# A change to a kernel

A Trainium2 kernel in raw Bass. Each change is traced through the code before it is run; then its result is given, and at the end why.

## The inputs

From the reference program:

~~~python
D_MODEL = 1024
BATCH = 1
SEQ = 256
DEPTH = 2
GRID_W = 64
CTX_LEN = 256
HEAD_DIM = 64
A_Q_HEADS = 8
A_KV_HEADS = 2
B_HEADS = 4
B_KEY_DIM = 128
B_VAL_DIM = 128
HGRN_CHUNK = 32
C_HEADS = 16
NA_ROWS = 8
NA_COLS = 16
D_FF = 2816
CONV_W = 3
ROPE_THETA = 10000.0
Q_BLOCK = 128
EPS = 1e-6
ATTN_SCALE = HEAD_DIM ** -0.5
HGRN_SCALE = B_KEY_DIM ** -0.5
N_EVEN = (DEPTH + 1) // 2
N_ODD = DEPTH // 2
A_Q_W = A_Q_HEADS * HEAD_DIM
A_KV_W = A_KV_HEADS * HEAD_DIM
B_K_W = B_HEADS * B_KEY_DIM
B_V_W = B_HEADS * B_VAL_DIM
EVEN_IN_W = A_Q_W + 2 * A_KV_W + 3 * B_K_W + 2 * B_V_W
EVEN_SPLITS = (A_Q_W, A_Q_W + A_KV_W, A_Q_W + 2 * A_KV_W, A_Q_W + 2 * A_KV_W + B_K_W,
               A_Q_W + 2 * A_KV_W + 2 * B_K_W, A_Q_W + 2 * A_KV_W + 3 * B_K_W,
               A_Q_W + 2 * A_KV_W + 3 * B_K_W + B_V_W)
EVEN_OUT_W = A_Q_W + B_V_W
C_W = C_HEADS * HEAD_DIM
CHUNK = 64
N_BRANCH = 3
POOL_GROUPS = 4
POOL_GW = 128
POOL_W = POOL_GROUPS * POOL_GW
ML_HEADS = 4
ML_DH = 128
def setup_inputs(seed=0):
    out = dict(first_inputs(seed))
    for name, value in second_inputs(seed + 1).items():
        if name != "x":
            out[name + "_2"] = value
    return out
def setup_inputs(seed=0):
    import zlib
    import numpy as np
    out = dict(_drawn_inputs(seed))
    spreads = {}
    factors = {'even_q_norm': 3.875,
     'even_k_norm': 3.469,
     'odd_rpb': 4.942,
     'ml_b_i_2': 64.0,
     'moe_b_router_2': 6.178,
     'ml_norm_g_2': 3.133}
    for name, (base, spread) in spreads.items():
        noise = np.random.default_rng([zlib.crc32(name.encode()), seed]).standard_normal(out[name].shape)
        drawn = base * np.exp(spread * noise) if base else spread * noise
        out[name] = __import__('jax').numpy.asarray(drawn.astype(out[name].dtype))
    for name, factor in factors.items():
        out[name] = (out[name] * factor).astype(out[name].dtype)
    return out
~~~

## The kernel

This version passes the check below. Parts that the changes do not touch are left out, as marked.

~~~python
import numpy as np
import concourse.bass as bass
from concourse import mybir
from contextlib import ExitStack
P = 128
D, T, TC = 1024, 256, 512
KT = D // P
DEPTH = 2
A_HEADS, A_KV, DH = 8, 2, 64
B_HEADS, DK = 4, 128
C_HEADS = 16
GRID_W, NA_ROWS, NA_COLS = 64, 8, 16
# ... lines 13 to 18 left out
NEG = -1e30
CAP = 96
NSLOT, SLOT = 4, 2048
DOWN_W, EDOWN_W = FT // 2 * P, ET // 2 * P
LEVELS = (0, 1, 2, 4, 8, 16, 32, 64)
# ... lines 24 to 33 left out
def columns(parts):
    at, out = 0, {}
    for name, width in parts:
        out[name] = at
        at += width
# ... lines 39 to 45 stand in the diff
                 + [(f"n{i}_{l}", KT) for l in range(DEPTH) for i in range(4)]
                 + [("q_norm", 1), ("k_norm", 1), ("out_norm", 1)]
# ... lines 48 to 54 left out
def build(nc, dram, out):
    f32, u8, u32 = mybir.dt.float32, mybir.dt.uint8, mybir.dt.uint32
    ALU, ACT, AX = mybir.AluOpType, mybir.ActivationFunctionType, mybir.AxisListType
    base = {}
    units = {}
    at = 0
    for name, n, _ in STAGES:
        base[name], units[name] = at, n
# ... lines 63 to 66 left out
    with ctx:
        def sb(name, shape, dt=f32):
            return ctx.enter_context(nc.sbuf_tensor(name, shape, dt))
        sems = {}
        def S(name):
            if name not in sems:
                sems[name] = ctx.enter_context(nc.semaphore(name))
            return sems[name]
        ring = sb("ring", [P, NSLOT, SLOT])
        X = sb("X", [P, KT, TC])
        H = sb("H", [P, KT, TC])
        Y = sb("Y", [P, KT, TC])
        MIX = sb("MIX", [P, KT, TC])
        PROJ = sb("PROJ", [P, 12288])
        VT = sb("VT", [P, 2560])
        SC = sb("SC", [P, 2048])
        PR = sb("PR", [P, 2, TC])
        PTB = sb("PTB", [P, 2, TC])
# ... lines 85 to 98 stand in the diff
        rt = sb("rt", [P, 2, 72])
        rsel = sb("rsel", [P, 2, 2, N_EXPERTS])
        widx = sb("widx", [P, 2, 8], u32)
# ... lines 102 to 104 left out
        B = [ctx.enter_context(nc.psum_tensor(f"bank{i}", [P, 512], f32)) for i in range(8)]
        def C(name, width):
            return cst[:, CONSTS[name]:CONSTS[name] + width]
        def W(name, width):
            return par[:, PARAMS[name]:PARAMS[name] + width]
        ident, mean_d, mean_dk, mean_dh = C("ident", P), C("mean_d", P), C("mean_dk", P), C("mean_dh", P)
        ones = C("ones", P)
        eps = C("eps", 1)
        nsel = C("nsel", 12)
        def flat(ap):
            return ap.rearrange("p a b -> p (a b)")
        slot_full = [S(f"slot{i}_full") for i in range(NSLOT)]
        unit_done = S("unit_done")
        lin_free = S("lin_free")
# ... lines 119 to 125 left out
        tile_base, tb = {}, 0
# ... lines 127 to 139 left out
        def proj0(i):
            return PROJ[:, i * TC:(i + 1) * TC]
# ... lines 142 to 145 left out
        BI = VT[:, 512:2560].rearrange("p (k n) -> p k n", n=512)
# ... lines 147 to 150 left out
        ATT, ATT_OUT = [], []
# ... lines 152 to 176 left out
        att_of = [[u for u in range(len(ATT)) if ATT[u][0] == l] for l in range(4)]
# ... lines 178 to 185 left out
        def fox_bias(h, qt):
            return X[:, h, T:TC] if qt else MIX[:, h // 2, T + (h % 2) * P:T + (h % 2 + 1) * P]
# ... lines 188 to 194 stand in the diff
        def mod_bank(n):
            return B[4 + 2 * (n % 2) if n < MOD_A else 4][:, 0:2 * P]
# ... lines 197 to 212 left out
        def mix_ml(h):
            return MIX[:, h, 0:T]
        def mix_fox(h):
# ... lines 216 to 232 stand in the diff
        WD = flat(Y[0:N_EXPERTS, 0:4, :])
        HTOK = flat(MIX[:, 0:4, :]).rearrange("p (j d) -> p j d", d=D)
        XG = flat(MIX[:, 4:6, :])[:, 0:KT * CAP].rearrange("p (k n) -> p k n", n=CAP)
# ... lines 236 to 238 left out
        SELW = Y[:, 5, 0:2 * CAP].rearrange("p (j n) -> p j n", n=CAP)
# ... lines 240 to 246 left out
        def _(sp):
            sp.dma_start(fst[:, :], dram["first"]).then_inc(S("first_in"), 16)
# ... lines 249 to 263 left out
            for name, n, w in STAGES:
                src = dram[name]
# ... lines 266 to 292 left out
        def _(pe):
# ... lines 294 to 441 left out
            def gqa_step(i):
                if i < 6:
# ... lines 444 to 446 left out
                    pe.matmul(B[4 + 2 * (i % 2)][:, 0:TC], mean_dh, MIX[:, i, :], start=True, stop=True).then_inc(S("gqa_ms"), 1)
                if i >= 1:
                    pe.wait_ge(S("gqa_n"), i)
                    if i >= 3:
# ... lines 451 to 499 stand in the diff
                    for k in range(KT):
                        if lo == 0:
# ... lines 502 to 510 left out
            def mlstm(l):
# ... lines 512 to 530 left out
                def sums(h):
                    pe.wait_ge(S("ml_p"), ML_HEADS * l + h + 1)
                    if h >= 2:
                        pe.wait_ge(S("ml_h"), ML_HEADS * l + h - 1)
                    b = ml_bank("nd", h)
                    for col, left in ((0, lambda j: V2[:, j, h * P:(h + 1) * P]), (T, lambda j: ones)):
                        pe.matmul(b[:, col:col + T], left(0), MP[:, h, 0:T], start=True, stop=False)
                        mm = pe.matmul(b[:, col + P:col + T], left(1), MP[:, h, T:T + P], start=False, stop=True)
                    mm.then_inc(S("ml_nd"), 1)
# ... lines 540 to 671 left out
            u0, t0 = base["proj0"], tile_base["proj0"]
# ... lines 673 to 677 left out
                tm_unit(u0 + 11 + j, t0 + 22 + 4 * j, 4)
            pe.wait_ge(S("gqa_rot"), 6)
# ... lines 680 to 687 stand in the diff
            norm(1, TC)
            norm(2, TC)
# ... lines 690 to 737 left out
        def _(act):
# ... lines 739 to 752 left out
            def copy_out(name, tile, unit, dst, src_cols, func=ACT.Copy, scale=1.0):
                act.wait_ge(unit_done, base[name] + unit + 1)
                act.activation(dst, B[(tile_base[name] + tile) % 4][:, 0:src_cols], func, scale=scale).then_inc(lin_free, 1)
# ... lines 756 to 765 left out
            def conv_ffn(l, width):
# ... lines 767 to 769 left out
                def pair(j, it):
                    act.wait_ge(unit_done, it * NSLOT + (u0 + j + 1))
                    act.wait_ge(S("ffn_hid"), it * NSLOT + (l * FT + j + 1))
                    for t in range(2):
                        col = lambda w: cw[:, bass.ds(it * (4 * NSLOT) + 4 * (t * FT + j) + w, 1)]
                        mm = act.activation(CONV[:, j % 2, t, 0:width], B[(t0 + 2 * j + t) % 4][:, 0:width], ACT.Identity,
                                            bias=col(3), scale=col(1))
# ... lines 777 to 797 left out
            def attention(l):
                us = att_of[l]
                n0 = us[0]
                def exps(u):
# ... lines 802 to 805 left out
                    src = score_bank(l, u)[:, 0:nk] if l == 0 else biased(l, u, nk)
                    act.activation(prob(l, u)[:, 0:nk], src, ACT.Exp, bias=stat[:, u % 4:u % 4 + 1], scale=1.0 if l == 0 else -1.0,
                                   accum_out=stat[:, 4 + u % 4:5 + u % 4]).then_inc(S("att_exp"), 1)
                def turned(u):
# ... lines 810 to 813 left out
                    act.activation(PTB[:, u % 2, 0:nk], turn_bank(l, u)[:, 0:nk], ACT.Copy).then_inc(S("att_ptc"), 1)
                n, late = len(us) // 2, turn_lag(l)
                for i in range(n + late):
                    if i < n:
                        exps(us[2 * i])
                        exps(us[2 * i + 1])
# ... lines 820 to 826 stand in the diff
                    if i >= late:
# ... lines 828 to 836 left out
            def gqa_step(i):
                if i < 6:
                    act.wait_ge(lin_free, tile_base["proj0"] + i + 1 + 4)
                    act.activation(MIX[:, i, :], proj0(i), ACT.Square).then_inc(S("gqa_sq"), 1)
                if i >= 1:
                    act.wait_ge(S("gqa_ms"), i)
# ... lines 843 to 890 stand in the diff
                step(act.activation(rows[0:12, 1, :], B[5][0:12, T:TC], ACT.Abs, bias=W(f"b_f{l}", 1)[0:12]))
                step(act.activation(rows[0:12, 1, :], rows[0:12, 1, :], ACT.Exp, scale=-1.0))
                act.activation(rows[0:12, 1, :], rows[0:12, 1, :], ACT.Ln, bias=1.0).then_inc(S("ml_ln"), 1)
                act.wait_ge(S("ml_bm"), l + 1)
                act.activation(rows[0:4, 2, :], rows[0:4, 2, :], ACT.Exp, scale=-1.0).then_inc(S("ml_rows"), 1)
            def mlstm(l):
                def weights(h):
                    act.wait_ge(S("ml_w"), ML_HEADS * l + h + 1)
                    act.activation(MW[:, h, :], MW[:, h, :], ACT.Exp).then_inc(S("ml_e"), 1)
                def square(h):
                    act.wait_ge(S("ml_h"), ML_HEADS * l + h + 1)
                    act.activation(MW[:, h, 0:T], MH[:, h, :], ACT.Square).then_inc(S("ml_sq"), 1)
                def rms(h):
                    act.wait_ge(S("ml_ms"), ML_HEADS * l + h + 1)
                    act.activation(MP[:, h, 0:T], ml_bank("bc", h)[:, 0:T], ACT.Sqrt, bias=eps).then_inc(S("ml_rt"), 1)
# ... lines 906 to 933 left out
            act.activation(cs[:, :, 0:2], fst[:, 0:2 * KT].rearrange("p (k s) -> p k s", s=2), ACT.Silu).then_inc(S("cs_ready"), 1)
# ... lines 935 to 941 left out
            act.wait_ge(S("consts_in"), 16)
# ... lines 943 to 960 stand in the diff
            root(1, TC)
# ... lines 962 to 1063 left out
        def _(dve):
# ... lines 1065 to 1107 left out
            def attention(l):
                us = att_of[l]
                def maxima(u):
# ... lines 1111 to 1116 left out
                    else:
# ... lines 1118 to 1121 left out
                        ins = dve.tensor_tensor_reduce(biased(l, u, nk), s, added, -1.0, 3e38, ALU.add, ALU.min, top)
# ... lines 1123 to 1149 left out
            def gqa_prep():
                step(dve.tensor_scalar(qw[:, :], W("q_norm", 1), float(DH) ** -0.5, None, ALU.mult))
                tmp = SC[:, 0:T]
                for i in range(7):
                    if i < 6:
# ... lines 1155 to 1157 left out
                        dve.scalar_tensor_tensor(out=proj0(i), in0=proj0(i), scalar=qw[:, 0:1] if i < 4 else W("k_norm", 1),
                                                 in1=r, op0=ALU.mult, op1=ALU.mult).then_inc(S("gqa_n"), 1)
                    if i >= 1:
                        lat = proj0(i - 1)[:, 0:T]
                        dve.wait_ge(S("gqa_sw"), i)
                        step(dve.tensor_tensor(tmp, B[5 + 2 * ((i - 1) % 2)][:, 0:T], C("sin", T), ALU.mult))
# ... lines 1164 to 1261 stand in the diff
                cw = W(f"conv{l}", 2 * FT * 4)
                seqs = width // T
                def pair(j, it):
                    dve.wait_ge(S("conv_c"), it * NSLOT + (l * FT + j + 1))
                    for w, dst, src in ((0, slice(1, T), slice(0, T - 1)), (2, slice(0, T - 1), slice(1, T))):
                        for t in range(2):
# ... lines 1268 to 1270 left out
                            ins = dve.scalar_tensor_tensor(out=o, in0=u, scalar=col, in1=o, op0=ALU.mult, op1=ALU.add)
                        if w == 0:
                            ins.then_inc(S("conv_l"), 1)
                            dve.wait_ge(S("conv_l"), it * NSLOT + (l * FT + j + 1))
                    ins.then_inc(S("conv_d"), 1)
# ... lines 1276 to 1281 left out
            def causal_conv(l):
                w = W(f"ml_conv{l}", 32)
                for i in range(8):
                    dve.wait_ge(S("ml_c"), 8 * l + i + 1)
                    u = B[(tile_base[f"tproj{l}"] + 4 + i) % 4]
                    for s in range(1, 4):
                        o = P2[:, 4 + i, s:T]
                        ins = dve.scalar_tensor_tensor(out=o, in0=u[:, 0:T - s], scalar=w[:, 4 * i + 3 - s:4 * i + 4 - s], in1=o,
# ... lines 1290 to 1293 left out
            def gate_rows(l):
                dve.wait_ge(S("ml_ln"), l + 1)
                z, soft, bsum, a, m = (rows[0:12, 2, :], rows[0:12, 1, :], rows[0:12, 3, :], rows[0:4, 4, :], rows[0:4, 5, :])
# ... lines 1297 to 1306 left out
                    dve.tensor_tensor(fox_bias(h, 0), s[:, 0:P], C("causal_add", 2 * P)[:, P:], ALU.add)
                    dve.tensor_tensor(fox_bias(h, 1), s[:, 0:T], C("causal_add", 2 * P), ALU.add).then_inc(S("fox_dm"), 1)
# ... lines 1309 to 1319 left out
                def products(h):
                    dve.wait_ge(S("ml_e"), ML_HEADS * l + h + 1)
                    dve.tensor_tensor(MW[:, h, 0:P], MW[:, h, 0:P], C("causal_mul", P), ALU.mult)
                    step(dve.tensor_tensor(MW[:, h, T:T + P], MW[:, h, T:T + P], C("causal_mul", P), ALU.mult))
                    dve.wait_ge(S("ml_s"), ML_HEADS * l + h + 1)
                    dve.scalar_tensor_tensor(out=MP[:, h, :], in0=ml_bank("s", h)[:, 0:T + P], scalar=float(DK) ** -0.5, in1=MW[:, h, :],
                                             op0=ALU.mult, op1=ALU.mult).then_inc(S("ml_p"), 1)
# ... lines 1327 to 1394 left out
            def router():
                dve.wait_ge(S("rt_mm"), 1)
                for j in range(2):
# ... lines 1398 to 1402 left out
                    dve.tensor_tensor(r[:, 18:19], r[:, 9:10], r[:, 8:9], ALU.subtract).then_inc(S("rt_d"), 1)
                for j in range(2):
# ... lines 1405 to 1414 left out
                    dve.tensor_tensor(r[:, 48:56], r[:, 32:40], r[:, 40:48], ALU.add).then_inc(S("rt_w"), 1)
                dve.wait_ge(S("rt_t"), 1)
                step(dve.tensor_copy(wrow[:, :], B[6][0:N_EXPERTS, 0:T]))
# ... lines 1418 to 1426 stand in the diff
            mod_factors(0, 0, 1)
            modulate(0, 0, TC)
            gqa_prep()
# ... lines 1430 to 1437 stand in the diff
            conv_ffn(0, TC)
            gate(3, 3, TC)
# ... lines 1440 to 1470 left out
            def select(slot, weight):
                for j in range(2):
                    dve.tensor_scalar(SEL[:, j, :], C("iota", CAP), rt[:, j, slot], None, ALU.is_equal)
                    ins = dve.tensor_scalar(SELW[:, j, :], C("iota", CAP), rt[:, j, slot], rt[:, j, weight], ALU.is_equal, ALU.mult)
# ... lines 1475 to 1500 left out
        def _(pool):
# ... lines 1502 to 1506 left out
            def conv_ffn(l, width):
                t0 = tile_base[f"up{l}"]
                def pair(j, it):
                    pool.wait_ge(lin_free, it * (2 * NSLOT) + (t0 + 2 * j + 2 + 4))
                    pool.tensor_tensor(PROJ[:, bass.ds(it * (NSLOT * width) + j * width, width)], CONV[:, j % 2, 0, 0:width],
                                       CONV[:, j % 2, 1, 0:width], ALU.mult).then_inc(S("ffn_hid"), 1)
# ... lines 1513 to 1518 left out
            def window_means(l):
                pool.wait_ge(lin_free, tile_base[f"tproj{l}"] + 4 + 4)
                for g, w in enumerate(POOL_WINDOWS):
                    src, s, n = P2[:, g, :], 1, 0
                    while s < w:
                        dst = PSC[:, n % 2, :]
                        pool.tensor_copy(dst[:, 0:s], src[:, 0:s])
                        step(pool.tensor_tensor(dst[:, s:T], src[:, s:T], src[:, 0:T - s], ALU.add))
                        src, s, n = dst, 2 * s, n + 1
                    step(pool.tensor_tensor(PSC[:, 2, :], src, C("rcount", 4 * T)[:, g * T:(g + 1) * T], ALU.mult))
# ... lines 1529 to 1537 stand in the diff
            for v in range(2, 2 * C_HEADS):
                if v >= 4:
                    pool.wait_ge(S("att_m"), att_of[1][0] + v - 3)
                pool.dma_start(bias_slot(v), dram["bias"][v]).then_inc(S(f"bias{v % 4}_in"), 16)
# ... lines 1542 to 1547 left out
def constants():
    c = np.zeros((P, CONSTS["_end"]), np.float32)
    def put(name, a):
        c[0:a.shape[0], CONSTS[name]:CONSTS[name] + a.shape[1]] = a
# ... lines 1552 to 1564 left out
    freq = np.float32(10000.0) ** (-np.arange(n_freq, dtype=np.float32) / np.float32(n_freq))
    ang = np.concatenate([(t // GRID_W)[None, :].astype(np.float32) * freq[:, None],
# ... lines 1567 to 1573 stand in the diff
    put("rcount", np.broadcast_to(np.concatenate([1.0 / np.minimum(t + 1, w) for w in POOL_WINDOWS])[None, :], (P, 4 * T)))
# ... lines 1575 to 1589 stand in the diff
    out = {}
    def tiles(w, n=2 * P):
        k, cols = w.shape
        return np.ascontiguousarray(w.reshape(k // P, P, cols // n, n).transpose(2, 1, 0, 3)).reshape(cols // n, P, -1)
    def paired(a, b):
        k, cols = a.shape
# ... lines 1596 to 1599 left out
    def down(w):
        k, cols = w.shape
        h = k // P // 2
        return np.ascontiguousarray(w.reshape(2, h, P, cols // P, P).transpose(3, 0, 2, 1, 4)).reshape(2 * cols // P, P, h * P)
    w = f["even_w_in"][0]
# ... lines 1605 to 1611 stand in the diff
    out["mod_a"], out["mod_b"] = mods[0:MOD_A], mods[MOD_A:]
    for l in range(DEPTH):
# ... lines 1614 to 1631 left out
    def put(name, a):
        p[0:a.shape[0], PARAMS[name]:PARAMS[name] + a.shape[1]] = a
    def cols(v):
        return v.reshape(-1, P).T
    first = np.zeros((P, FIRST["_end"]), np.float32)
# ... lines 1637 to 1670 left out
    bias = np.full((C_HEADS, T, T), NEG, np.float32)
# ... lines 1672 to 1681 left out
    dram = {n: nc.dram_tensor("in_" + n, a.shape, mybir.dt.from_np(a.dtype), kind="ExternalInput").ap() for n, a in arrays.items()}
# ... lines 1683 to 1687 left out
~~~

## The check

Each version is built for the chip and then run in the instruction-level simulator with its race detector on. The run must end, and the outputs must be finite and agree with the reference within bounds. A version can fail by a data race, a semaphore race, a deadlock, NaN or inf, wrong values, a read of memory that it has not written, or a refusal by the build. The simulator fills memory that was never written with NaN and refuses most reads of bytes that still belong to an earlier tile.

## Change 1, to the kernel above

~~~diff
--- before.py
+++ after.py
@@ -39,7 +39,7 @@
     out["_end"] = at
     return out
 CONSTS = columns([("ident", P), ("mean_d", P), ("mean_dk", P), ("mean_dh", P), ("ones", P), ("swap", P),
-                  ("cos", T), ("sin", T), ("reset", TC), ("causal_add", 2 * P), ("causal_mul", P), ("nsel", 12),
+                  ("cos", T), ("sin", T), ("causal_add", 2 * P), ("causal_mul", P), ("nsel", 12),
                   ("rcount", 4 * T), ("ones_row", T), ("iota", CAP), ("eps", 1)])
 FIRST = columns([("c", KT * 2), ("sel", 2)])
 PARAMS = columns([(f"b_mod{l}", 48) for l in range(DEPTH)]
@@ -85,14 +85,14 @@
         RT = sb("RT", [P, TC])
         cst = sb("cst", [P, CONSTS["_end"]])
         par = sb("par", [P, PARAMS["_end"]])
-        lmask = sb("lmask", [P, 2 * len(LEVELS) * P], u8)
+        lmask = sb("lmask", [P, 6 * 32], u8)
         MOD = sb("MOD", [P, DEPTH, 48, 2])
         AB = sb("AB", [P, 4, KT, 2])
         fst = sb("fst", [P, FIRST["_end"]])
         cs = MIX[:, 6, 0:32 * KT].rearrange("p (k c) -> p k c", c=32)
         stat = sb("stat", [P, 16])
-        DEC = sb("DEC", [P, 16])
-        ST = sb("ST", [P, B_HEADS, P])
+        DEC = sb("DEC", [P, 2, B_HEADS, 4])
+        SCB = sb("SCB", [P, 4 * B_HEADS, 32])
         rows = sb("rows", [16, 6, T])
         qw = sb("qw", [P, 1])
         acol = sb("acol", [P, 2, ML_HEADS])
@@ -188,7 +188,7 @@
         def prob(l, u):
             if u % 4 < 2:
                 return PR[:, u % 4, :]
-            return H[:, 2 + u % 4, :] if l == 0 else Y[:, u % 4 - 2, :]
+            return MIX[:, 2 + u % 4, :] if l == 0 else Y[:, u % 4 - 2, :]
         def biased(l, u, nk):
             return SC[:, (u % 4) * TC:(u % 4) * TC + nk] if l == 1 else H[:, 4 + u % 4, T:T + nk]
         MROW = MIX[:, 7, :].rearrange("p (s t) -> p s t", s=2)
@@ -216,17 +216,30 @@
             return MIX[:, 4 + h, T:TC]
         def mix_pool(g):
             return MIX[:, 4 + g, 0:T]
-        HK = Y[:, 0:4, :]
-        HB = Y[:, 4:8, :]
-        HX = [H[:, 0:4, :], H[:, 4:8, :], MIX[:, 4:8, :]]
-        HSOFT = [HX[0], PROJ[:, 0:4 * TC].rearrange("p (h t) -> p h t", t=TC)]
+        HA = [H[:, 4:8, :], H[:, 0:4, :]]
+        HC = [Y[:, 0:4, :], Y[:, 4:8, :]]
         GRT = [RT[:, :], SC[:, TC:2 * TC]]
-        HKT = HB
         SCv = SC[:, :].rearrange("p (h t) -> p h t", t=TC)
         HQ = PROJ[:, 6 * TC:10 * TC].rearrange("p (h t) -> p h t", t=TC)
-        HZ = [PROJ[:, (10 + 4 * d) * TC:(14 + 4 * d) * TC].rearrange("p (h t) -> p h t", t=TC) for d in range(2)]
+        HZ = [PROJ[:, (14 - 4 * d) * TC:(18 - 4 * d) * TC].rearrange("p (h t) -> p h t", t=TC) for d in range(2)]
         HG = PROJ[:, 18 * TC:22 * TC].rearrange("p (h t) -> p h t", t=TC)
         ORDER = [(2, 3, 0, 1), (3, 2, 1, 0)]
+        HST = flat(Y[:, 0:6, :]).rearrange("p (n v) -> p n v", v=P)
+        HALF = B_HEADS * TC
+        def crossed(buf, at, width, m):
+            return bass.AP(buf, at, [[KT * TC, P], [2 * m, width // (2 * m)], [HALF + m, 2], [1, m]])
+        def later(ap, d, m):
+            return ap.rearrange("p (n s m) -> p n s m", s=2, m=m)[:, :, 1 - d, :]
+        def block_decay(h, m, for_queries):
+            if for_queries:
+                at, step = 10 * TC + 2 * m - 1, HALF - m
+            else:
+                at, step = 14 * TC + 2 * m - 1, -HALF - m
+            return bass.AP(PROJ, at + h * TC, [[24 * TC, P], [2 * m, TC // (2 * m)], [step, 2], [0, m]])
+        def hg_tail_bank(n):
+            return B[(0, 1, 6, 7)[n % 4]]
+        def carried(d, h):
+            return HZ[d][:, h, 0:3 * P].rearrange("p (c t) -> p c t", t=P)
         CONV = SC[:, :].rearrange("p (b s t) -> p b s t", b=2, s=2)
         def hid(width):
             return lambda i: PROJ[:, bass.ds(i * width, width)] if not isinstance(i, int) else PROJ[:, i * width:(i + 1) * width]
@@ -451,49 +464,98 @@
                         pe.wait_ge(S("gqa_rot"), i - 2)
                     pe.matmul(B[5 + 2 * ((i - 1) % 2)][:, 0:T], C("swap", P), proj0(i - 1)[:, 0:T], start=True, stop=True)\
                       .then_inc(S("gqa_sw"), 1)
-            def hgrn(d):
-                nl = len(LEVELS)
-                for i in range(nl):
-                    if i == 0:
-                        pe.wait_ge(S("hg_k"), d + 1)
-                        pe.wait_ge(S("hg_q"), 1)
-                    else:
-                        pe.wait_ge(S("hg_x"), d * (nl - 1) + i)
-                    for h in range(B_HEADS):
-                        n = d * nl * B_HEADS + i * B_HEADS + h
-                        if i > 0:
-                            pe.wait_ge(S("hg_cp"), n - B_HEADS + 1)
-                        for c in range(4):
-                            cols = slice(c * P, (c + 1) * P)
-                            a, b = (HK[:, h, cols], HQ[:, h, cols]) if i == 0 else (HX[i % 3][:, h, cols],) * 2
-                            mm = pe.matmul(B[h][:, cols], a, b, start=True, stop=True)
-                        mm.then_inc(S("hg_mm"), 1)
+            def hgrn_near(i):
                 for h in range(B_HEADS):
-                    pe.wait_ge(S("hg_cp"), (d * nl + nl - 1) * B_HEADS + h + 1)
+                    if i >= 2:
+                        pe.wait_ge(S("hg_x"), (i - 2) * B_HEADS + h + 1)
+                    elif i == 1:
+                        pe.wait_ge(S("hg_a"), 2 * h + 2)
+                    if i >= 2 and h == 0:
+                        pe.wait_ge(S("hg_cp"), i - 1)
                     for c in range(4):
-                        pe.matmul(B[4 + h][:, c * P:(c + 1) * P], BI[:, c, h * P:(h + 1) * P], SCv[:, h, c * P:(c + 1) * P],
-                                  start=d == 0 and c == 0, stop=False, skip_group_check=True)
-                pe.wait_ge(S("hg_kt"), d + 1)
+                        for d in range(2):
+                            for b in range(4):
+                                at = c * P + 32 * b
+                                out = B[i % 2][32 * b:32 * b + 32, (4 * h + c) * 32:(4 * h + c + 1) * 32]
+                                if i == 0:
+                                    mm = pe.matmul(out, HC[d][:, h, at:at + 32], HQ[:, h, at:at + 32], start=d == 0, stop=d == 1)
+                                else:
+                                    mm = pe.matmul(later(out, d, LEVELS[i]), HC[d][:, h, at:at + 32],
+                                                   later(HA[d][:, h, at:at + 32], d, LEVELS[i]), start=True, stop=True)
+                    mm.then_inc(S("hg_mm"), 1)
+            def hgrn_far(i):
                 for h in range(B_HEADS):
+                    pe.wait_ge(S("hg_x"), (i - 2) * B_HEADS + h + 1)
                     for c in range(4):
-                        mm = pe.transpose(B[h][:, c * P:(c + 1) * P], HX[1][:, h, c * P:(c + 1) * P], ident)
-                    mm.then_inc(S("hg_ktt"), 1)
-                for i, c in enumerate(ORDER[d]):
-                    for h in range(B_HEADS):
-                        if i > 0:
-                            pe.wait_ge(S("hg_s"), d * 3 * B_HEADS + (i - 1) * B_HEADS + h + 1)
-                            mm = pe.matmul(B[4 + h][:, c * P:(c + 1) * P], ST[:, h, :], HX[0][:, h, c * P:(c + 1) * P],
-                                           start=False, stop=d == 1 and i == 3, skip_group_check=True)
-                        if i < 3:
-                            pe.wait_ge(S("hg_ktc"), d * B_HEADS + h + 1)
-                            mm = pe.matmul(B[h][:, 0:P], HKT[:, h, c * P:(c + 1) * P], BI[:, c, h * P:(h + 1) * P],
-                                           start=True, stop=True)
-                            mm.then_inc(S("hg_u"), 1)
-                mm.then_inc(S("hg_done"), 1)
+                        at = c * P
+                        if i == 6:
+                            for b in range(4):
+                                d, s, t = b % 2, 32 * b, 32 * (b ^ 1)
+                                mm = pe.matmul(B[2 + h][s:s + 32, at + t:at + t + 32], HC[d][:, h, at + s:at + s + 32],
+                                               HA[d][:, h, at + t:at + t + 32], start=True, stop=True)
+                        else:
+                            for d in range(2):
+                                s, t = 64 * d, 64 * (1 - d)
+                                mm = pe.matmul(B[2 + h][s:s + 64, at + t:at + t + 64], HC[d][:, h, at + s:at + s + 64],
+                                               HA[d][:, h, at + t:at + t + 64], start=True, stop=True)
+                    mm.then_inc(S("hg_mm"), 1)
+            def hgrn_tail():
+                for h in range(B_HEADS):
+                    pe.wait_ge(S("hg_x"), 6 * B_HEADS + h + 1)
+                    if h == 0:
+                        pe.wait_ge(S("hg_cp"), 6)
+                    for d in range(2):
+                        n = 2 * h + d
+                        if n >= 4:
+                            pe.wait_ge(S("hg_ktc"), n - 3)
+                        for i in range(3):
+                            c = ORDER[d][i]
+                            mm = pe.transpose(hg_tail_bank(n)[:, i * P:(i + 1) * P], HC[d][:, h, c * P:(c + 1) * P], ident)
+                        mm.then_inc(S("hg_ktt"), 1)
+                def updates(i):
+                    for n in range(2 * B_HEADS):
+                        h, d = n // 2, n % 2
+                        mm = pe.matmul(B[(0, 6, 0)[i] + n // 4][:, (n % 4) * P:(n % 4 + 1) * P], carried(d, h)[:, i, :],
+                                       BI[:, ORDER[d][i], h * P:(h + 1) * P], start=True, stop=True)
+                        mm.then_inc(S("hg_u"), 1)
+                def states(i, h):
+                    for d in range(2):
+                        c = ORDER[d][i + 1]
+                        mm = pe.matmul(B[2 + h][:, c * P:(c + 1) * P], HST[:, 8 * i + 2 * h + d, :], HA[d][:, h, c * P:(c + 1) * P],
+                                       start=False, stop=i == 2, skip_group_check=True)
+                    return mm
+                pe.wait_ge(S("hg_ktc"), 2 * B_HEADS)
+                updates(0)
+                updates(1)
+                for h in range(B_HEADS):
+                    if h == 0:
+                        pe.wait_ge(S("hg_dg"), 4)
+                    for c in range(4):
+                        pe.matmul(B[2 + h][:, c * P:(c + 1) * P], BI[:, c, h * P:(h + 1) * P], SCv[:, h, c * P:(c + 1) * P],
+                                  start=c == 0, stop=False, skip_group_check=True)
+                pe.wait_ge(S("hg_s1"), 2)
+                updates(2)
+                for h in range(B_HEADS):
+                    states(0, h)
+                for h in range(B_HEADS):
+                    pe.wait_ge(S("hg_s"), 2 * h + 2)
+                    states(1, h)
+                for h in range(B_HEADS):
+                    pe.wait_ge(S("hg_s"), 2 * B_HEADS + 2 * h + 2)
+                    states(2, h).then_inc(S("hg_done"), 1)
             def hgrn_norm():
                 for h in range(B_HEADS):
                     pe.wait_ge(S("hg_sq"), h + 1)
-                    pe.matmul(B[h][:, 0:TC], mean_dk, H[:, h, :], start=True, stop=True).then_inc(S("hg_ms"), 1)
+                    for c in range(4):
+                        mm = pe.matmul(B[6][:, 4 * h + c:4 * h + c + 1], SCv[:, h, c * P:(c + 1) * P], mean_dk[:, 0:1],
+                                       start=True, stop=True)
+                mm.then_inc(S("hg_ms"), 1)
+                pe.wait_ge(S("hg_r"), 1)
+                for h in range(B_HEADS):
+                    for c in range(4):
+                        mm = pe.matmul(hg_tail_bank(h)[:, c * P:(c + 1) * P], stat[:, 4 * h + c:4 * h + c + 1].to_broadcast([P, P]), ident,
+                                       start=True, stop=True)
+                    mm.then_inc(S("hg_rb"), 1)
             def small_gates(l):
                 ws = W(f"w_small{l}", KT * 16).rearrange("p (k n) -> p k n", n=16)
                 for lo, n, col in ((0, 4, 0), (4, 12, T)):
@@ -680,8 +742,11 @@
             pe.wait_ge(lin_free, t0 + 34 + 4)
             attention(0)
             pe.wait_ge(S("att_oc"), pairs_to(0))
-            hgrn(0)
-            hgrn(1)
+            for i in range(6):
+                hgrn_near(i)
+            hgrn_far(6)
+            hgrn_far(7)
+            hgrn_tail()
             hgrn_norm()
             pe.wait_ge(S("hg_mix"), 4)
             wout("wout0", MIX, TC)
@@ -820,7 +885,6 @@
                     if l == 0:
                         for m in mods_at(i)[:1]:
                             mod_row(m)
-                        hgrn_early(2 * i)
                     if l >= 2:
                         for g in gates_at(i):
                             gate_tile(l - 2, g)
@@ -843,48 +907,24 @@
                     if i >= 3:
                         act.wait_ge(S("gqa_n"), i - 2)
                     act.activation(GRT[(i - 1) % 2], B[4 + 2 * ((i - 1) % 2)][:, 0:TC], ACT.Sqrt, bias=eps).then_inc(S("gqa_rt"), 1)
-            def soft_part(d, i):
-                soft = HSOFT[d]
-                if i == 0:
-                    step(act.activation(soft, HZ[d], ACT.Abs))
-                elif i == 1:
-                    step(act.activation(soft, soft, ACT.Exp, scale=-1.0))
-                else:
-                    act.activation(soft, soft, ACT.Ln, bias=1.0).then_inc(S("hg_ln"), 1)
-            def hgrn_keys(d):
-                act.activation(HK, HZ[d], ACT.Sigmoid, scale=-1.0).then_inc(S("hg_k"), 1)
-            def hgrn_early(i):
-                if i == 0:
-                    act.wait_ge(lin_free, tile_base["proj0"] + 34 + 4)
-                    hgrn_keys(0)
-                elif i in (2, 4, 6):
-                    soft_part(0, i // 2 - 1)
-            def hgrn(d):
-                nl = len(LEVELS)
-                if d == 1:
-                    act.wait_ge(S("hg_kt"), d)
-                    hgrn_keys(d)
-                for i in range(1, nl):
-                    act.wait_ge(S("hg_d"), d * (nl - 1) + i)
-                    act.activation(HX[i % 3], HX[i % 3], ACT.Exp).then_inc(S("hg_e"), 1)
-                    if d == 0 and 2 <= i <= 4:
-                        if i == 2:
-                            act.wait_ge(S("att_s"), att_of[0][-1] + 1)
-                        soft_part(1, i - 2)
-                act.wait_ge(S("hg_mm"), (d * nl + 7) * B_HEADS)
-                act.activation(HX[0], HB, ACT.Exp).then_inc(S("hg_e0"), 1)
-                act.wait_ge(S("hg_dk"), d + 1)
-                act.activation(HX[1], HX[1], ACT.Exp).then_inc(S("hg_ek"), 1)
+            def hgrn():
+                act.activation(qw[:, :], eps, ACT.Sqrt)
                 for h in range(B_HEADS):
-                    act.wait_ge(S("hg_ktt"), d * B_HEADS + h + 1)
-                    act.activation(HKT[:, h, :], B[h][:, :], ACT.Copy).then_inc(S("hg_ktc"), 1)
+                    act.wait_ge(S("hg_mm"), 7 * B_HEADS + h + 1)
+                    act.activation(SCv[:, h, :], B[2 + h][:, :], ACT.Copy).then_inc(S("hg_sc"), 1)
+                for n in range(2 * B_HEADS):
+                    act.wait_ge(S("hg_ktt"), n + 1)
+                    act.activation(carried(n % 2, n // 2), hg_tail_bank(n)[:, 0:3 * P].rearrange("p (c t) -> p c t", t=P), ACT.Copy)\
+                       .then_inc(S("hg_ktc"), 1)
+                for j in range(2):
+                    act.wait_ge(S("hg_u"), 4 * j + 4)
+                    act.activation(flat(HST[:, 4 * j:4 * j + 4, :]), B[j][:, :], ACT.Copy).then_inc(S("hg_s1"), 1)
             def hgrn_norm():
-                act.wait_ge(S("hg_done"), 2)
                 for h in range(B_HEADS):
-                    act.activation(H[:, h, :], B[4 + h][:, :], ACT.Square).then_inc(S("hg_sq"), 1)
-                for h in range(B_HEADS):
-                    act.wait_ge(S("hg_ms"), h + 1)
-                    act.activation(SCv[:, h, :], B[h][:, :], ACT.Sqrt, bias=eps).then_inc(S("hg_rt"), 1)
+                    act.wait_ge(S("hg_done"), h + 1)
+                    act.activation(SCv[:, h, :], B[2 + h][:, :], ACT.Square).then_inc(S("hg_sq"), 1)
+                act.wait_ge(S("hg_ms"), 1)
+                act.activation(stat[:, :], B[6][:, 0:16], ACT.Sqrt, bias=eps).then_inc(S("hg_rt"), 1)
             def gate_rows(l):
                 act.wait_ge(S("sg_mm"), l + 1)
                 act.activation(rows[0:4, 0, :], B[5][0:4, 0:T], ACT.Identity, bias=W(f"b_i{l}", 1)[0:4])
@@ -943,18 +983,23 @@
             root(0, TC)
             shift(0, 0, TC, 0)
             for i in range(22):
-                copy_out("proj0", i, i // 2, proj0(i), TC, ACT.Silu if 6 <= i < 10 or i >= 18 else ACT.Copy)
+                if 10 <= i < 18:
+                    act.wait_ge(unit_done, base["proj0"] + i // 2 + 1)
+                    act.activation(flat(Y[:, :, :])[:, ((i - 14) % 8) * TC:((i - 14) % 8 + 1) * TC], B[(tile_base["proj0"] + i) % 4][:, :],
+                                   ACT.Sigmoid, scale=-1.0)
+                    copy_out("proj0", i, i // 2, proj0(i), TC, ACT.Sigmoid)
+                else:
+                    copy_out("proj0", i, i // 2, proj0(i), TC, ACT.Silu if 6 <= i < 10 or i >= 18 else ACT.Copy)
                 if i % 2 == 1 and 2 <= i // 2 < 9:
                     gqa_step(i // 2 - 2)
             for j in range(3):
                 for t in range(4):
                     if j < 2:
-                        copy_out("proj0", 22 + 4 * j + t, 11 + j, BI[:, t, j * T:(j + 1) * T], T)
+                        copy_out("proj0", 22 + 4 * j + t, 11 + j, BI[:, t, j * T:(j + 1) * T], T, scale=float(DK) ** -0.5)
                     else:
                         copy_out("proj0", 22 + 4 * j + t, 11 + j, AV[:, t, :], P)
             attention(0)
-            hgrn(0)
-            hgrn(1)
+            hgrn()
             hgrn_norm()
             to_y("wout0", TC)
             squares(1, Y, TC, lin_free, tile_base["wout0"] + 5, 1)
@@ -1164,98 +1209,67 @@
                         step(dve.tensor_tensor(lat, lat, C("cos", T), ALU.mult))
                         dve.tensor_tensor(lat, lat, tmp, ALU.add).then_inc(S("gqa_rot"), 1)
                         dve.wait_ge(S("gqa_rot"), i)
-            def log_forget(d):
-                dve.memset(SC[:, :], 0.0)
-                dve.wait_ge(S("hg_ln"), d + 1)
-                dve.wait_ge(S("hg_k"), d + 1)
-                step(dve.scalar_tensor_tensor(out=HZ[d], in0=HZ[d], scalar=0.0, in1=HSOFT[d], op0=ALU.min, op1=ALU.subtract))
-            def sums(d, h):
-                o, g = (HB[:, h, :], HZ[d][:, h, :]) if d == 0 else (HB[:, h, ::-1], HZ[d][:, h, ::-1])
-                ins = dve.tensor_tensor_scan(o, C("reset", TC), g, 0.0, ALU.mult, ALU.add)
-                if h == B_HEADS - 1:
-                    step(ins)
             def hgrn_early(i):
-                if i == 3:
-                    dve.wait_ge(lin_free, tile_base["proj0"] + 10 + 4)
-                    dve.tensor_scalar(HQ, HQ, float(DK) ** -0.5, None, ALU.mult).then_inc(S("hg_q"), 1)
-                elif i == 12:
-                    log_forget(0)
-                elif 14 <= i < 14 + B_HEADS:
-                    sums(0, i - 14)
-            def hgrn(d):
-                nl = len(LEVELS)
-                if d == 1:
-                    dve.wait_ge(S("hg_done"), d)
+                if i == 0:
+                    dve.wait_ge(lin_free, tile_base["proj0"] + 34 + 4)
+                elif 4 <= i < 4 + 2 * B_HEADS:
+                    h, d = (i - 4) // 2, i % 2
+                    dve.tensor_tensor(HA[d][:, h, :], HQ[:, h, :], HZ[d][:, h, :], ALU.mult).then_inc(S("hg_a"), 1)
+            def hgrn():
+                def extend(i):
+                    m = LEVELS[i]
                     for h in range(B_HEADS):
-                        sums(d, h)
-                def halves(ap, m):
-                    v = ap.rearrange("p h (n s m) -> p (h n) s m", s=2, m=m)
-                    return v[:, :, 0, :], v[:, :, 1, :]
-                def split(ap, m):
-                    first, second = halves(ap, m)
-                    return (second, first) if d == 0 else (first, second)
-                def differences(i):
-                    m = LEVELS[i]
-                    if i >= 4:
-                        dve.wait_ge(S("hg_mm"), (d * nl + i - 2) * B_HEADS)
-                    bq, bk = split(HB, m)
-                    xq, xk = split(HX[i % 3], m)
-                    edge = bk[:, :, m - 1:m] if d == 0 else bk[:, :, 0:1]
-                    n = B_HEADS * TC // (2 * m)
-                    dve.tensor_tensor(xq, bq, edge.to_broadcast([P, n, m]), ALU.subtract)
-                    dve.tensor_tensor(xk, edge.to_broadcast([P, n, m]), bk, ALU.subtract).then_inc(S("hg_d"), 1)
-                def products(i):
-                    m = LEVELS[i]
-                    dve.wait_ge(S("hg_e"), d * (nl - 1) + i)
-                    xq, xk = split(HX[i % 3], m)
-                    dve.tensor_tensor(xq, xq, split(HQ, m)[0], ALU.mult)
-                    dve.tensor_tensor(xk, xk, split(HK, m)[1], ALU.mult).then_inc(S("hg_x"), 1)
+                        dve.wait_ge(S("hg_mm"), i * B_HEADS + h + 1)
+                        q, k = crossed(H, h * TC, TC, m), crossed(Y, h * TC, TC, m)
+                        dve.tensor_tensor(q, q, block_decay(h, m, True), ALU.mult)
+                        ins = dve.tensor_tensor(k, k, block_decay(h, m, False), ALU.mult)
+                        if i == 7:
+                            ends = [HZ[0][:, h, n - 1::P] for n in (64, 128)]
+                            dve.tensor_tensor(DEC[:, 0, h, :], ends[0], ends[1], ALU.mult)
+                            ends = [HZ[1][:, h, n - 1::P] for n in (64, 128)]
+                            ins = dve.tensor_tensor(DEC[:, 1, h, :], ends[0], ends[1], ALU.mult)
+                        ins.then_inc(S("hg_x"), 1)
+                    if i < 7:
+                        dve.wait_ge(S("hg_x"), i * B_HEADS)
+                        f = PROJ[:, 10 * TC:18 * TC].rearrange("p (n m) -> p n m", m=2 * m)
+                        step(dve.tensor_tensor(f[:, :, 2 * m - 1], f[:, :, 2 * m - 1], f[:, :, m - 1], ALU.mult))
                 def take(i):
-                    for h in range(B_HEADS):
-                        n = (d * nl + i) * B_HEADS + h
-                        dve.wait_ge(S("hg_mm"), n + 1)
-                        mask = lmask[:, (d * nl + i) * P:(d * nl + i + 1) * P].unsqueeze(1).to_broadcast([P, 4, P])
-                        dve.copy_predicated(SCv[:, h, :].rearrange("p (c t) -> p c t", t=P), mask,
-                                            B[h][:, :].rearrange("p (c t) -> p c t", t=P)).then_inc(S("hg_cp"), 1)
-                dve.wait_ge(S("hg_k"), d + 1)
-                for i in range(1, nl + 2):
-                    if i < nl:
-                        differences(i)
-                    if 2 <= i <= nl:
-                        products(i - 1)
-                    if i >= 2:
-                        take(i - 2)
-                dve.wait_ge(S("hg_e0"), d + 1)
-                last = P - 1 if d == 0 else 0
-                ends = HX[0].rearrange("p h (c t) -> p (h c) t", t=P)[:, :, last]
-                step(dve.tensor_copy(DEC[:, :], ends))
-                dve.tensor_tensor(HX[0], HX[0], HQ, ALU.mult)
-                b = HB.rearrange("p h (c t) -> p (h c) t", t=P)
-                dve.tensor_tensor(HX[1].rearrange("p h (c t) -> p (h c) t", t=P), b[:, :, last:last + 1].to_broadcast([P, 16, P]),
-                                  b, ALU.subtract).then_inc(S("hg_dk"), 1)
-                dve.wait_ge(S("hg_ek"), d + 1)
-                dve.tensor_tensor(HX[1], HX[1], HK, ALU.mult).then_inc(S("hg_kt"), 1)
-                for i in range(3):
-                    for h in range(B_HEADS):
-                        dve.wait_ge(S("hg_u"), d * 12 + i * B_HEADS + h + 1)
-                        if i == 0:
-                            ins = dve.tensor_copy(ST[:, h, :], B[h][:, 0:P])
-                        else:
-                            c = ORDER[d][i]
-                            if h == 0:
-                                dve.wait_ge(S("hg_s"), d * 12 + i * B_HEADS)
-                            ins = dve.scalar_tensor_tensor(out=ST[:, h, :], in0=ST[:, h, :], scalar=DEC[:, 4 * h + c:4 * h + c + 1],
-                                                           in1=B[h][:, 0:P], op0=ALU.mult, op1=ALU.add)
-                        ins.then_inc(S("hg_s"), 1)
-                if d == 0:
-                    log_forget(1)
+                    dve.wait_ge(S("hg_mm"), i * B_HEADS + B_HEADS)
+                    src = B[i % 2][:, :].rearrange("p (c t) -> p c t", t=32)
+                    if i == 0:
+                        ins = dve.tensor_copy(SCB[:, :, :], src)
+                    else:
+                        mask = lmask[:, 32 * i:32 * i + 32].unsqueeze(1).to_broadcast([P, 4 * B_HEADS, 32])
+                        ins = dve.copy_predicated(SCB[:, :, :], mask, src)
+                    ins.then_inc(S("hg_cp"), 1)
+                take(0)
+                for i in range(1, 8):
+                    extend(i)
+                    if i < 6:
+                        take(i)
+                for i in range(1, 3):
+                    if i == 1:
+                        dve.wait_ge(S("hg_s1"), 2)
+                    for n in range(2 * B_HEADS):
+                        h, d = n // 2, n % 2
+                        c = ORDER[d][i]
+                        if i == 2:
+                            dve.wait_ge(S("hg_s"), n + 1)
+                        dve.wait_ge(S("hg_u"), 8 * i + n + 1)
+                        dve.scalar_tensor_tensor(out=HST[:, 8 * i + n, :], in0=HST[:, 8 * (i - 1) + n, :], scalar=DEC[:, d, h, c:c + 1],
+                                                 in1=B[(0, 6, 0)[i] + n // 4][:, (n % 4) * P:(n % 4 + 1) * P], op0=ALU.mult, op1=ALU.add)\
+                           .then_inc(S("hg_s"), 1)
             def hgrn_norm():
                 for h in range(B_HEADS):
-                    dve.wait_ge(S("hg_rt"), h + 1)
-                    step(dve.reciprocal(SCv[:, h, :], SCv[:, h, :]))
-                    step(dve.scalar_tensor_tensor(out=MIX[:, 4 + h, :], in0=B[4 + h][:, :], scalar=W("out_norm", 1),
-                                                  in1=SCv[:, h, :], op0=ALU.mult, op1=ALU.mult))
-                    dve.tensor_tensor(MIX[:, 4 + h, :], MIX[:, 4 + h, :], HG[:, h, :], ALU.mult).then_inc(S("hg_mix"), 1)
+                    dve.wait_ge(S("hg_done"), h + 1)
+                    ins = dve.scalar_tensor_tensor(out=MIX[:, 4 + h, :], in0=B[2 + h][:, :], scalar=W("out_norm", 1),
+                                                   in1=HG[:, h, :], op0=ALU.mult, op1=ALU.mult)
+                step(ins)
+                dve.wait_ge(S("hg_rt"), 1)
+                dve.reciprocal(stat[:, :], stat[:, :]).then_inc(S("hg_r"), 1)
+                for h in range(B_HEADS):
+                    dve.wait_ge(S("hg_rb"), h + 1)
+                    dve.tensor_tensor(MIX[:, 4 + h, :], MIX[:, 4 + h, :], hg_tail_bank(h)[:, :], ALU.mult).then_inc(S("hg_mix"), 1)
             def conv_ffn(l, width):
                 name = f"up{l}"
                 t0 = tile_base[name]
@@ -1418,9 +1432,10 @@
                 dve.tensor_tensor(WD.rearrange("p (e t) -> p e t", t=T), wrow[:, :].unsqueeze(1).to_broadcast([N_EXPERTS, N_EXPERTS, T]),
                                   ident[0:N_EXPERTS, 0:N_EXPERTS].unsqueeze(2).to_broadcast([N_EXPERTS, N_EXPERTS, T]),
                                   ALU.mult).then_inc(S("rt_wr"), 1)
+            dve.memset(B[5][:, T:TC], 0.0)
             dve.memset(cs[:, :, :], 0.0).then_inc(S("cs_ready"), 1)
             dve.wait_ge(S("masks_in"), 16)
-            step(dve.tensor_copy(lmask[:, :], SC[:, :]))
+            step(dve.tensor_copy(lmask[:, :], SC[:, 0:6 * 32]))
             dve.wait_ge(S("consts_in"), 16)
             dve.wait_ge(S("params_in"), 16)
             mod_vectors(0, MOD_A)
@@ -1430,8 +1445,7 @@
             attention(0)
             mod_vectors(MOD_A, 48)
             mod_factors(0, 1, 4)
-            hgrn(0)
-            hgrn(1)
+            hgrn()
             hgrn_norm()
             gate(1, 1, TC)
             modulate(2, 2, TC)
@@ -1529,9 +1543,15 @@
                     step(pool.tensor_tensor(P2[:, g, :], PSC[:, 2, :], P2[:, g, :], ALU.subtract))
                     pool.sem_inc(S("pool_d"), 1)
             pool.sem_inc(S("ffn_hid"), 2)
-            pool.dma_start(SC[:, :], dram["level_masks"]).then_inc(S("masks_in"), 16)
+            pool.dma_start(SC[:, 0:6 * 32], dram["level_masks"]).then_inc(S("masks_in"), 16)
             for v in range(2):
                 pool.dma_start(bias_slot(v), dram["bias"][v]).then_inc(S(f"bias{v % 4}_in"), 16)
+            pool.wait_ge(S("hg_cp"), 6)
+            pool.wait_ge(S("hg_sc"), B_HEADS)
+            for b in range(4):
+                rows_of = slice(32 * b, 32 * b + 32)
+                pool.tensor_copy(SC[rows_of, :].rearrange("p (c t) -> p c t", t=P)[:, :, 32 * b:32 * b + 32], SCB[rows_of, :, :])\
+                    .then_inc(S("hg_dg"), 1)
             residual(1, TC)
             conv_ffn(0, TC)
             residual(3, TC)
@@ -1567,7 +1587,6 @@
                           (t % GRID_W)[None, :].astype(np.float32) * freq[:, None]]).astype(np.float32)
     put("cos", np.cos(ang)[i % half])
     put("sin", np.sin(ang)[i % half])
-    put("reset", np.broadcast_to((np.arange(TC) % P != 0).astype(np.float32), (P, TC)))
     put("causal_add", np.concatenate([np.zeros((P, P)), np.where(i[None, :] <= i[:, None], 0.0, NEG)], axis=1))
     put("causal_mul", (i[:, None] <= i[None, :]).astype(np.float32))
     put("nsel", -np.eye(12))
@@ -1575,15 +1594,10 @@
     put("ones_row", np.ones((P, T)))
     put("iota", np.broadcast_to(np.arange(CAP)[None, :], (P, CAP)))
     put("eps", np.full((P, 1), EPS))
-    m = np.zeros((P, 2, len(LEVELS), P), np.float32)
-    for n, b in enumerate(LEVELS):
-        if b == 0:
-            m[:, :, n, :] = np.eye(P)[:, None, :]
-        else:
-            same = i[:, None] // (2 * b) == i[None, :] // (2 * b)
-            first = (i // b) % 2 == 0
-            m[:, 0, n, :] = same & first[:, None] & ~first[None, :]
-            m[:, 1, n, :] = same & ~first[:, None] & first[None, :]
+    m = np.zeros((P, 6, 32), np.float32)
+    s, t = i[:, None] % 32, np.arange(32)[None, :]
+    for n, b in enumerate(LEVELS[0:6]):
+        m[:, n, :] = s == t if b == 0 else (s // (2 * b) == t // (2 * b)) & (s // b != t // b)
     return c, m.reshape(P, -1)
 def layout(x):
     f = {k: np.asarray(v) for k, v in x.items()}
@@ -1605,7 +1619,7 @@
     aq, ak, av, bq, bf, bb, bi, bg = (w[:, a:b] for a, b in ((0, 512), (512, 640), (640, 768), (768, 1280), (1280, 1792),
                                                             (1792, 2304), (2304, 2816), (2816, 3328)))
     kk = [ak[:, 0:DH], ak[:, 0:DH], ak[:, DH:], ak[:, DH:]]
-    out["proj0"] = tiles(np.concatenate([aq, *kk, bq, bf, bb, bg, bi, av, av], axis=1))
+    out["proj0"] = tiles(np.concatenate([aq, *kk, bq, bb, bf, bg, bi, av, av], axis=1))
     out["proj1"] = tiles(f["odd_w_qkv"][0])
     out["wout0"], out["wout1"] = tiles(f["even_w_out"][0]), tiles(f["odd_w_out"][0])
     mods = np.concatenate([tiles(f["w_mod"][l]) for l in range(DEPTH)])
~~~

### Trace

1. The hunks in order.
   - `CONSTS` loses "reset". `lmask` becomes [P,192]. `DEC` becomes [P,2,4,4]. `ST` goes and `SCB` [P,16,32] comes.
   - `prob` for l=0 moves from H to MIX[:,4..5].
   - New views: HA (H), HC (Y), HZ with its halves swapped, HST (Y 0:6), `crossed`, `block_decay`, `carried`, tail banks 0,1,6,7.
   - PE: `hgrn_near`, `hgrn_far`, `hgrn_tail` and `hgrn_norm`, over hg_mm, hg_x, hg_cp, hg_ktt, hg_u, hg_s1, hg_s, hg_done, hg_rb.
   - ACT: the early keys go; new copies (hg_sc, hg_ktc, hg_s1); a second sigmoid into Y in the proj0 loop; BI scaled.
   - DVE: `extend`, `take`, the state chain, a memset of B[5] upper half, a shorter mask copy.
   - Pool: four diagonal copies (hg_dg). Host: masks [P,192] and columns bb before bf.

2. Space. Per partition `lmask` falls from 2048 to 192 bytes, `cst` loses 2048, `ST` gives back the 2048 that `SCB` takes, and `DEC` grows by 64. The total shrinks.

3. Do the projection tiles land where the views read? Tiles 10..13 are now bb, at PROJ 10*TC, and `HZ[1]` starts at (14-4)*TC=10*TC. Their keys go to Y slot (10-14)%8=4, which is `HC[1]`. Tile 14 is bf: PROJ 14*TC, Y slot 0. These match. The Y write carries no increment, but the next ACT instruction's `lin_free` does, and the Trainium skill gives ScalarE a strict FIFO queue. PE waits for `t0 + 34 + 4` before `attention(0)`.

4. Level algebra, m=1. `HA = HQ*HZ` is q·f and HC is k. `near(1)` writes `later(out, d, 1)`: odd columns for d=0, even for d=1, so the bank is full. `extend(1)`: `crossed(H,...)` addresses `HA[1]` first halves, then +HALF+m, `HA[0]` second halves. Query decay starts at 10*TC+2m-1 (`HZ[1]`, second block's end), then +HALF-m gives 14*TC+m-1 (`HZ[0]`, first block's end). Keys mirror that. The update `f[2m-1] *= f[m-1]` keeps the invariant. The last trip, m=64, reads indices 63 and 127, and `DEC` takes their product. Partition steps 4096 and 24*512=12288 equal the rows; three free dimensions fit the 3-D patterns.

5. Counts for hg_mm and hg_x. `near(2)` h=0 waits hg_x 1, from `extend(1)` h=0. `far(6)` waits 17+h, from `extend(5)`. `far(7)` waits 21+h. The tail waits 25+h, from `extend(7)`, whose incremented instruction is the DEC product. `extend(7)` waits hg_mm 29+h, and 32 are issued. No cycle appears.

6. Could banks 0 and 1 be rewritten before DVE takes them? `near(2)` writes bank 0 and waits hg_cp 1, `take(0)`; `near(5)` waits 4, `take(3)`, the earlier user of bank 1. The tail waits 6, all takes. `take(0)` leaves off-diagonal rubbish in SCB, but masks 1..5 overwrite every s≠t in the 32-block. `take(i)` writes SCB behind a `step` in `extend(i)`, itself behind `take(i-1)` on the DVE queue.

7. Does ACT's copy of `B[2 + h]` read unwritten PSUM? Far levels fill only off-diagonal 32-blocks. B[4] was filled by `gqa_ms` over 0:TC, B[2] and B[3] by projection tiles, and B[5] by swap columns 0:T plus the new memset of T:TC. The stale diagonal is replaced by Pool after hg_cp 6 and hg_sc 4. Pool reads and writes SBUF only; PE waits hg_dg 4.

8. Accumulation in `B[2+h]`: start at c==0 clears the bits of the bank over all four quadrants. The skill's PSUM page has later columns overwrite and the states then add. In `near(0)` the d=0 start precedes d=1 in each quadrant, and the next c's start clears only bits of finished sums.

9. Tail reuse. `carried` overwrites HZ of head h after its transposes, which waited for `extend(7)` of h. Transpose n=4 into bank 0 waits hg_ktc 1. `updates(0)` waits 8. HST occupies Y 0:6, over keys whose last readers, the transposes, precede `updates(0)`; ACT writes HST after hg_u 4 and 8. `updates(2)` reuses banks 0,1 after hg_s1 2. DVE's second round waits hg_s n+1 for its source; maximum hg_u is 24.

10. Can DVE read a bank that PE still writes? In `updates(1)` n=0..3 share B[6], while DVE n=0 waits only `hg_u` 9. PE may then be writing quarters 1..3. The bytes are disjoint, but the skill's PSUM page says two engines on one bank and quadrant collide even at disjoint columns. hg_s1 2 delays DVE by two ACT copies without ordering the remaining matmuls. `updates(2)` with banks 0,1 has the same form. No byte is shared; the exposure remains at bank granularity.

11. `hgrn_norm`: ACT `Square` and DVE `scalar_tensor_tensor` both wait hg_done h+1 and read `B[2 + h]`. Two reads race over no value, yet the same page counts read with read as a bank collision. A second exposure of that kind.

12. The rest of the norm. Squares go to SCv after its PE readers, which precede hg_done. The one-column means go to B[6], last read by DVE before hg_s. `stat` is rooted, inverted under hg_r, and spread by identity into banks 0,1,6,7. Each is read after its own hg_rb. MIX products sit behind `step(ins)`. Value: BI carries DK^-0.5, linear in the output, replacing the scale on HQ.

13. MIX[:,4..5] as `prob`: the gqa squares there are consumed before hg and attention begin, since PE waits gqa_rot 6. `qw` written by ACT's dummy root follows ACT's attention(0) work, past DVE's uses. DVE's removed early waits are replaced by `lin_free` at i==0, which covers all 34 tiles and so also H being free.

14. Weighing. Values, counts, initial contents and byte-level orders close. The riskiest accesses are the shared-bank pairs of steps 10 and 11. No line orders them by bank; only disjoint bytes (`(n % 4) * P`) and read-only use keep them from touching. A check by bytes lets them through, while a check by bank would report a conflict. A pass is forecast, with a PSUM bank conflict as the main alternative.

Verdict before the run: it passes the check (chance of passing: 64 in 100).

### Result

The version failed with a data race.

~~~text
PsumBankConflict: PSUM bank conflict (core 0): DVE READ(bank6) and the earlier PE WRITE(bank6) both use PSUM bank 6, partitions 0-31, and nothing orders them: the earlier instruction is PE instruction #1896 and engine DVE is only synchronized with PE instructions through #1893.
Prior Instruction I-3235 :  PE Matmult out=[dt.float32@bank6_set+384:[[512, 128], [1, 128]]] in=[dt.float32@VT_set+1664:[[2560, 128], [1, 128]], dt.float32@PROJ_set+5760:[[12288, 128], [1, 128]]] start_tensor_calc=True stop_tensor_calc=True tile_size=(128, 128) tile_position=(0, 0)  update:S[hg_u]++1
Current Instruction I-10458 : DVE TensorScalarPtr wait:S[hg_u]>=9 out=[dt.float32@Y_set+1024:[[4096, 128], [1, 128]]] in=[dt.float32@Y_set:[[4096, 128], [1, 128]], dt.float32@DEC_set+3:[[32, 128], [1, 1]], dt.float32@bank6_set:[[512, 128], [1, 128]]] op0=AluOpType.mult reverse0=False op1=AluOpType.add reverse1=False apply_transpose=False is_tensor_scalar_addr=False is_scalar_tensor_tensor=True is_tensor_tensor_scan=False negate_second_output=False  update:S[hg_s]++1
~~~

## Trying a fix

Step 10 found this fault: DVE's `hg_u` wait of 9 covers `updates(1)` n=0; PE #1896 writes n=3, `bank6+384`. A repair can wait for each bank's fourth matmul, in both rounds. Step 11's unordered reads of `B[2 + h]` need `hg_sq` instead of `hg_done`.

~~~diff
--- before.py
+++ after.py
@@ -1256,5 +1256,5 @@
                         if i == 2:
                             dve.wait_ge(S("hg_s"), n + 1)
-                        dve.wait_ge(S("hg_u"), 8 * i + n + 1)
+                        dve.wait_ge(S("hg_u"), 8 * i + 4 * (n // 4) + 4)
                         dve.scalar_tensor_tensor(out=HST[:, 8 * i + n, :], in0=HST[:, 8 * (i - 1) + n, :], scalar=DEC[:, d, h, c:c + 1],
                                                  in1=B[(0, 6, 0)[i] + n // 4][:, (n % 4) * P:(n % 4 + 1) * P], op0=ALU.mult, op1=ALU.add)\
@@ -1262,5 +1262,5 @@
             def hgrn_norm():
                 for h in range(B_HEADS):
-                    dve.wait_ge(S("hg_done"), h + 1)
+                    dve.wait_ge(S("hg_sq"), h + 1)
                     ins = dve.scalar_tensor_tensor(out=MIX[:, 4 + h, :], in0=B[2 + h][:, :], scalar=W("out_norm", 1),
                                                    in1=HG[:, h, :], op0=ALU.mult, op1=ALU.mult)
~~~

DVE now waits for `hg_u` 12, 16, 20 and 24, each after the last write to the bank read. PE issues all 24 updates before its first `hg_s` wait, so no cycle arises. `hg_sq` reaches h+1 from ACT alone after `hg_done`, so DVE's read follows both the states and `Square`. No space changes. The remaining risk is a later fault, in values or in bank order, that this stop hid. Chance of passing: 82 in 100.

The patched version passed the check.

The pass confirms that ordering DVE behind whole banks removes the reported conflict; it was not run on a chip. This cures the fault. It gives up DVE's updates beside the remaining matmuls of the same bank. The `hg_sq` line was not tested alone, so no run shows whether the check demands it; the bank rule does ask for an order between those two reads. "need `hg_sq`" is too narrow: ACT's `Square` could wait for DVE's read instead. For the first fault, PE could raise `hg_u` once per bank, with the counts of ACT and DVE changed to match.

## Why change 1 failed

The rule is on the Trainium skill's PSUM page: accesses by two engines to one bank and quadrant need an order even at disjoint columns, reads against reads included. Before the change each `hg_u` matmul had its bank `B[h]` to itself until DVE's `hg_s`, and DVE's norm read `B[4 + h]` behind `hg_rt`, so behind `Square`. On a chip an overlap could raise `PSUM_COLLISION` and give wrong data; whether these overlap there was not run.

The trace in hindsight. Step 10 found the exact pair and cited the bank rule. Step 14 then set it aside with "A check by bytes lets them through", although the same sentence says that a check by bank would report a conflict. Assuming that the detector works by bytes was unsupported; the cited rule already settled the case.

Step 11 was sound too, and step 14 dismissed it in the same way. The message does not report that pair, and no run shows whether the checker would have stopped on it. The patched version does not have it, because DVE there waits on `hg_sq`.

The counts in steps 2, 4 and 5 hold on recounting.

To carry over. When several matmuls write one PSUM bank and quadrant and raise a semaphore one by one, a wait for a reader's own columns is not enough. Check that the reader on another engine waits for the last of them, or that the remaining matmuls wait until it has read. Where two engines read one bank and quadrant after the same wait, check that something orders those reads.
